# A change to a kernel

A Trainium2 kernel in Tile for eight cores. Each change is traced through the code before it is run; then its result is given, and at the end why.

## The inputs

From the reference program:

~~~python
D_MODEL = 1024
BATCH = 1
SEQ = 1024
DEPTH = 1
ML_WIDTH = D_MODEL // 2
ML_HEADS = 4
ML_HEAD_DIM = ML_WIDTH // ML_HEADS
ML_CHUNK = 128
G_WIDTH = D_MODEL // 4
G_HEADS = 4
G_HEAD_DIM = G_WIDTH // G_HEADS
G_CHUNK = 128
C_WIDTH = D_MODEL // 4
C_GROUPS = 4
CONV_WIDTH = 31
MIX_WIDTH = ML_WIDTH + G_WIDTH + C_WIDTH
P_IN = 4 * ML_WIDTH + 2 * ML_HEADS + 2 * G_WIDTH + 2 * C_WIDTH
N_EXPERTS = 16
N_GROUPS = 4
EXPERTS_PER_GROUP = N_EXPERTS // N_GROUPS
TOP_K = 2
D_EXPERT = D_MODEL // 2
DEEPNORM_ALPHA = (2.0 * DEPTH) ** 0.25
DEEPNORM_BETA = (8.0 * DEPTH) ** -0.25
LN_EPS = 1e-5
kernel_name = "hybrid_mlstm_gmlp_conv_groupmoe_deepnorm"
~~~

The reference program's inputs, by name, type and shape, before any split over the cores:

~~~text
x: bfloat16 [1, 1024, 1024]
w_in: bfloat16 [1, 1024, 3080]
b_in: bfloat16 [1, 3080]
mlstm_norm_w: bfloat16 [1, 512]
gmlp_norm_w: bfloat16 [1, 256]
gmlp_norm_b: bfloat16 [1, 256]
gmlp_ws: bfloat16 [1, 4, 128, 128]
gmlp_bs: bfloat16 [1, 4, 128]
conv_w: bfloat16 [1, 31, 256]
conv_b: bfloat16 [1, 256]
conv_norm_w: bfloat16 [1, 256]
conv_norm_b: bfloat16 [1, 256]
w_out: bfloat16 [1, 1024, 1024]
ln1_w: bfloat16 [1, 1024]
ln1_b: bfloat16 [1, 1024]
router_w: bfloat16 [1024, 16]
router_b: bfloat16 [16]
w_gate: bfloat16 [1, 16, 1024, 512]
w_up: bfloat16 [1, 16, 1024, 512]
w_down: bfloat16 [1, 16, 512, 1024]
ln2_w: bfloat16 [1, 1024]
ln2_b: bfloat16 [1, 1024]
~~~

## The kernel

This version passes the check below. Parts that the changes do not touch are left out, as marked.

~~~python
from concourse import bass, mybir
BF = mybir.dt.bfloat16
F32 = mybir.dt.float32
U32 = mybir.dt.uint32
I32 = mybir.dt.int32
ALU = mybir.AluOpType
ACTF = mybir.ActivationFunctionType
AX = mybir.AxisListType
ALPHA = 2.0 ** 0.25
GROUPS = [list(range(8))]
BIG = 1.0e30
def input_shard_spec():
    half = (None, None, None, "hbm")
    return {"w_gate": half, "w_up": half, "w_down": (None, None, "hbm", None)}
def bc(ap, shape):
    return ap.to_broadcast(shape)
def kernel(tc, ins, outs):
    build(tc, ins, outs, None)
def build(tc, ins, outs, stage):
# ... lines 20 to 22 left out
    lv = nc.vector.snap(pid_v // 2)
    pid_sp = nc.sync.partition_id()
    from contextlib import ExitStack
    ctx = ExitStack()
    with ctx:
        cst = ctx.enter_context(tc.sbuf_pool(name="cst", bufs=1))
        wk = ctx.enter_context(tc.sbuf_pool(name="wk", bufs=1))
        ps = ctx.enter_context(tc.psum_pool(name="ps", bufs=8))
        def psum(shape, dt=F32, name="ps"):
            return ps.tile(shape, dt, name=name, tag="ps")
        x = ins["x"][0]
# ... lines 34 to 91 stand in the diff
        gp.memset(idf[:], 0.0)
        gp.affine_select(out=idf[:], in_=idf[:], compare_op=ALU.not_equal, fill=1.0, base=0,
                         pattern=[[-1, 128]], channel_multiplier=1)
        nc.vector.tensor_copy(idb[:], idf[:])
        onesf = cst.tile([128, 128], F32, name="onesf")
        gp.memset(onesf[:], 1.0)
        triu = cst.tile([128, 128], F32, name="triu")
        gp.affine_select(out=triu[:], in_=onesf[:], compare_op=ALU.is_ge, fill=0.0, base=0,
                         pattern=[[1, 128]], channel_multiplier=-1)
        ntriu = cst.tile([128, 128], F32, name="ntriu")
        nc.vector.tensor_scalar_mul(ntriu[:], triu[:], -1.0)
        bigm = cst.tile([128, 128], F32, name="bigm")
        nc.vector.tensor_scalar(bigm[:], triu[:], -BIG, BIG, ALU.mult, ALU.add)
        onesb = cst.tile([1, 512], BF, name="onesb")
        nc.vector.memset(onesb[:], 1.0)
        one1 = cst.tile([1, 1], F32, name="one1")
        nc.vector.memset(one1[:], 1.0)
        cmk = cst.tile([128, 8, 8], F32, name="cmk")
        gp.memset(cmk[:], 1.0)
        gp.affine_select(out=cmk[:], in_=cmk[:], compare_op=ALU.is_ge, fill=0.0, base=-1,
                         pattern=[[1, 8], [-1, 8]], channel_multiplier=0)
        maskr = cst.tile([128, 1, 8], F32, name="maskr")
        nc.vector.tensor_copy(maskr[:], cmk[:, bass.ds(pid_v, 1), :])
        rst = cst.tile([128, 32], F32, name="rst")
        nc.vector.memset(rst[:], 1.0)
        nc.vector.memset(rst[:].rearrange("p (h r) -> p h r", r=8)[:, :, 0:1], 0.0)
        nhalf = cst.tile([128, 4], F32, name="nhalf")
        nc.vector.memset(nhalf[:], -0.5)
        iota16 = cst.tile([128, 16], F32, name="iota16")
        gp.iota(iota16[:], pattern=[[1, 16]], base=0, channel_multiplier=0,
                allow_small_or_imprecise_dtypes=True)
        def iota(shape, pattern, mult, base=0, dt=F32, name="io"):
            t = cst.tile(shape, dt, name=name)
            gp.iota(t[:], pattern=pattern, base=base, channel_multiplier=mult, allow_small_or_imprecise_dtypes=True)
            return t
        io128 = iota([128, 128], [[1, 128]], 0, dt=BF, name="io128")
        io8 = iota([128, 8], [[1, 8]], 0, name="io8")
        kio = iota([128, 11], [[1, 11]], 0, name="kio")
        sval = iota([128, 8], [[128, 8]], 1, name="sval")
        thr = iota([128, 11, 3], [[128, 11], [-128, 3]], 0, name="thr")
        thx = cst.tile([128, 11, 3], F32, name="thx")
# ... lines 133 to 143 stand in the diff
        for hf in range(2):
            pt = psum([128, 4, 160], BF)
            for j in range(4):
                k = hf * 4 + j
                nc.tensor.transpose(pt[:, j, 32:160], xo[:, k * 128:(k + 1) * 128], idb[:])
                nc.tensor.transpose(pt[:, j, 0:32], xh[:, k * 128:(k + 1) * 128], idb[0:32, 0:32])
            (nc.vector.tensor_copy if hf == 0 else nc.scalar.copy)(xT[:, hf * 4:hf * 4 + 4, :], pt[:])
        cwT = cst.tile([128, 2, 31], F32, name="cwT")
        wsT = cst.tile([128, 4, 128], BF, name="wsT")
        bsT = cst.tile([128, 4], F32, name="bsT")
        pt = psum([128, 2, 32], BF)
        for g in range(2):
            nc.tensor.transpose(pt[:, g, 0:31], cw_r[:, g * 128:(g + 1) * 128], idb[0:31, 0:31])
        nc.scalar.mul(cwT[:], pt[:, :, 0:31], 0.5)
        pt = psum([128, 512], BF)
        for h in range(4):
            nc.tensor.transpose(pt[:, h * 128:(h + 1) * 128], ws_r[:, h, :], idb[:])
        nc.vector.tensor_tensor(wsT[:], pt[:].rearrange("p (h t) -> p h t", h=4),
                                bc(triu[:].unsqueeze(1), [128, 4, 128]), ALU.mult)
        pt = psum([128, 4], BF)
        nc.tensor.transpose(pt[:, 0:4], bs_r[:], idb[0:4, 0:4])
# ... lines 165 to 172 stand in the diff
            for k in range(8):
# ... lines 174 to 181 stand in the diff
        nc.vector.scalar_tensor_tensor(nab[:], ifs[:, 4:8], -1.0, ifs[:, 4:8], ALU.mult, ALU.min)
        ex = wk.tile([128, 4], F32, name="ex")
        nc.scalar.activation(ex[:], nab[:], ACTF.Exp)
        ln = wk.tile([128, 4], F32, name="ln")
        nc.scalar.activation(ln[:], ex[:], ACTF.Ln, bias=1.0)
        lf = wk.tile([128, 4], F32, name="lf")
        nc.vector.scalar_tensor_tensor(lf[:], ifs[:, 4:8], 0.0, ln[:], ALU.min, ALU.subtract)
        pR = psum([128, 4, 128])
        for h in range(4):
            nc.tensor.matmul(pR[:, h, :], lhsT=bc(lf[:, h:h + 1], [128, 128]), rhs=ntriu[:], start=True, stop=False)
            nc.tensor.matmul(pR[:, h, :], lhsT=bc(ifs[:, h:h + 1], [128, 128]), rhs=idf[:], start=False, stop=True)
        pb = psum([128, 8])
# ... lines 194 to 197 left out
        R = wk.tile([128, 4, 128], F32, name="R", tag="RR")
        nc.scalar.copy(R[:], pR[:])
# ... lines 200 to 202 left out
        for h in range(4):
            nc.vector.tensor_tensor_scan(cm[:, h, :], R[:, h, :], R[:, h, :], -3.0e38, ALU.max, ALU.max)
        wls = wk.tile([128, 4], F32, name="wls")
        nc.vector.tensor_sub(wls[:], rcol[:], cm[:, :, 127])
        wl = wk.tile([128, 4], F32, name="wl")
        nc.scalar.activation(wl[:], wls[:], ACTF.Exp)
        mT = wk.tile([128, 4, 128], F32, name="mT", tag="MT")
        nc.vector.tensor_tensor(mT[:], cm[:], bc(bigm[:].unsqueeze(1), [128, 4, 128]), ALU.add)
        ET = wk.tile([128, 4, 128], F32, name="ET", tag="ET")
        for h in range(4):
            nc.scalar.activation(ET[:, h, :], mT[:, h, :], ACTF.Exp, bias=rcol[:, h:h + 1], scale=-1.0)
        prm = psum([128, 4])
        for h in range(4):
            nc.tensor.matmul(prm[:, h:h + 1], lhsT=cm[0:1, h, :], rhs=one1[:], start=True, stop=True)
        rmax = wk.tile([128, 4], F32, name="rmax")
        nc.vector.tensor_copy(rmax[:], prm[:])
        p_k = proj_tok(wk_, 0, 512, 512)
# ... lines 220 to 247 stand in the diff
            nc.tensor.transpose(pt[:, h, :], ksb[:, h * 128:(h + 1) * 128], idb[:])
        nc.vector.tensor_copy(kT[:], pt[:])
        p_q = psum([128, 4, 128])
        for h in range(4):
            nc.tensor.matmul(p_q[:, h, :], lhsT=brow[:, h * 128:(h + 1) * 128], rhs=onesb[:, 0:128],
                             start=True, stop=False)
            for k in range(8):
                nc.tensor.matmul(p_q[:, h, :], lhsT=wq_[:, k, h * 128:(h + 1) * 128], rhs=xT[:, k, 32:160],
                                 start=False, stop=(k == 7))
        qT = wk.tile([128, 4, 128], BF, name="qT")
        nc.scalar.copy(qT[:], p_q[:])
        pS = psum([128, 4, 128])
        for h in range(4):
# ... lines 261 to 273 stand in the diff
        nc.vector.bn_stats(bst[:], ug[:, 256:512])
        mv = wk.tile([128, 2], F32, name="mv")
        nc.vector.bn_aggr(mv[:], bst[:])
        rsg = rstd_of(mv[:, 1:2], 1e-5, 1, "rsg")
        z1 = wk.tile([128, 256], F32, name="z1", tag="RR")
        nc.vector.tensor_scalar(z1[:], ug[:, 256:512], mv[:, 0:1], rsg[:], ALU.subtract, ALU.mult)
        gp.tensor_tensor(z1[:], z1[:], gnw[:], ALU.mult)
        zb = wk.tile([128, 256], BF, name="zb")
        gp.tensor_tensor(zb[:], z1[:], gnb[:], ALU.add)
        pz = psum([128, 4, 64])
# ... lines 284 to 286 left out
        for h in range(4):
            nc.vector.scalar_tensor_tensor(hc[:, 512 + h * 64:512 + (h + 1) * 64], pz[:, h, :], bsT[:, h:h + 1],
                                           ug[:, h * 64:(h + 1) * 64], ALU.add, ALU.mult)
        cT = wk.tile([128, 2, 160], BF, name="cT")
        for g in range(2):
            pa = psum([128, 160])
            pbb = psum([128, 160])
            for (p, off) in ((pa, 0), (pbb, 256)):
                c0 = off + g * 128
                nc.tensor.matmul(p[:], lhsT=brow[:, 2568 + c0:2568 + c0 + 128], rhs=onesb[:, 0:160],
                                 start=True, stop=False)
                for k in range(8):
                    nc.tensor.matmul(p[:], lhsT=wc_[:, k, c0:c0 + 128], rhs=xT[:, k, :],
# ... lines 300 to 302 left out
            nc.vector.scalar_tensor_tensor(cT[:, g, :], th[:], 1.0, pa[:], ALU.add, ALU.mult)
            nc.vector.tensor_scalar(cT[:, g, 0:32], cT[:, g, 0:32], maskr[:, 0, 0:1], None, ALU.mult)
        pcv = psum([128, 256])
        for g in range(2):
            nc.tensor.matmul(pcv[:, g * 128:(g + 1) * 128], lhsT=onesb[:, 0:128],
                             rhs=cb_row[:, g * 128:(g + 1) * 128], start=True, stop=False)
            for j in range(31):
                nc.tensor.matmul(pcv[:, g * 128:(g + 1) * 128], lhsT=cT[:, g, 2 + j:130 + j],
                                 rhs=diag[:, g, j, :], start=False, stop=(j == 30))
        bst2 = wk.tile([128, 6], F32, name="bst2")
        nc.vector.bn_stats(bst2[:], pcv[:])
# ... lines 314 to 316 left out
        c1 = wk.tile([128, 256], F32, name="c1", tag="MT")
        nc.vector.tensor_scalar(c1[:], pcv[:], mv2[:, 0:1], rsc[:], ALU.subtract, ALU.mult)
        gp.tensor_tensor(c1[:], c1[:], cnw[:], ALU.mult)
        gp.tensor_tensor(c1[:], c1[:], cnb[:], ALU.add)
        c2 = wk.tile([128, 256], F32, name="c2", tag="ET")
        nc.scalar.activation(c2[:], c1[:], ACTF.Tanh, scale=0.5)
        nc.vector.tensor_scalar(c2[:], c2[:], 0.5, 0.5, ALU.mult, ALU.add)
        nc.vector.tensor_tensor(hc[:, 768:1024], c2[:], c1[:], ALU.mult)
        p_o = proj_tok(wo_, 0, 512, 1536)
        og = wk.tile([128, 512], F32, name="og")
# ... lines 327 to 333 stand in the diff
        nc.vector.tensor_tensor(gm[:], ag[:, :, 4:8].rearrange("p r h -> p h r"), mrb, ALU.mult)
        gsc = wk.tile([128, 32], F32, name="gsc")
        nc.vector.tensor_tensor_scan(gsc[:], rst[:], gm[:].rearrange("p h r -> p (h r)"), 0.0, ALU.mult, ALU.add)
        gsc3 = gsc[:].rearrange("p (h r) -> p h r", r=8)
        tot = gsc3[:, :, 7]
        nc.vector.tensor_tensor(am[:], ag[:, :, 0:4].rearrange("p r h -> p h r"), gsc3, ALU.subtract)
        nc.vector.tensor_tensor(am[:], am[:], bc(gsc3[:, :, 7:8], [128, 4, 8]), ALU.add)
        nc.vector.tensor_tensor(am[:], am[:], mrb, ALU.mult)
        pen = wk.tile([128, 1, 8], F32, name="pen")
        nc.vector.tensor_scalar(pen[:], maskr[:], BIG, -BIG, ALU.mult, ALU.add)
        nc.vector.tensor_tensor(am[:], am[:], bc(pen[:], [128, 4, 8]), ALU.add)
        M = wk.tile([128, 4], F32, name="M")
        nc.vector.reduce_max(M[:], am[:], axis=AX.X)
        nc.vector.tensor_tensor(M[:], M[:], tot, ALU.max)
        nc.vector.tensor_tensor(am[:], am[:], bc(M[:].unsqueeze(2), [128, 4, 8]), ALU.subtract)
        wt = wk.tile([128, 4, 8], F32, name="wt")
        nc.scalar.activation(wt[:], am[:], ACTF.Exp)
        mm = wk.tile([128, 4], F32, name="mm")
        nc.vector.tensor_tensor(mm[:], rmax[:], M[:], ALU.max)
        f12 = wk.tile([128, 3, 4], F32, name="f12")
        nc.vector.tensor_sub(f12[:, 0, :], rmax[:], mm[:])
# ... lines 355 to 370 stand in the diff
                    nc.tensor.matmul(pn[:, j, :], lhsT=qT[:, h, :], rhs=sst[:, r, h, :], start=(r == 0), stop=(r == 7))
            for j in range(2):
                h = hf * 2 + j
                nc.vector.scalar_tensor_tensor(num[:, h, :], pn[:, j, :], f12[:, 1, h:h + 1], nloc[:, h, :],
                                               ALU.mult, ALU.add)
        den = wk.tile([128, 4], F32, name="den")
        nc.vector.scalar_tensor_tensor(den[:], num[:, :, 128], -1.0, num[:, :, 128], ALU.mult, ALU.max)
        nc.vector.tensor_tensor(den[:], den[:], f12[:, 2, :], ALU.max)
        rden = wk.tile([128, 4], F32, name="rden")
        nc.vector.reciprocal(rden[:], den[:])
        bs4 = wk.tile([128, 4, 6], F32, name="bs4")
        mv4 = wk.tile([128, 4, 2], F32, name="mv4")
        for h in range(4):
            nc.vector.bn_stats(bs4[:, h, :], num[:, h, 0:128])
# ... lines 385 to 391 left out
        for h in range(4):
            nc.vector.tensor_scalar(ha[:, h, :], num[:, h, 0:128], mv4[:, h, 0:1], rs4[:, h:h + 1],
                                    ALU.subtract, ALU.mult)
        nc.vector.tensor_tensor(hc[:, 0:512], ha[:].rearrange("p h d -> p (h d)"), og[:], ALU.mult)
        hT = wk.tile([128, 8, 128], BF, name="hT", tag="XH")
        for hf in (1, 0):
            pt = psum([128, 4, 128], BF)
            for j in range(4):
                k = hf * 4 + j
                nc.tensor.transpose(pt[:, j, :], hc[:, k * 128:(k + 1) * 128], idb[:])
            (nc.vector.tensor_copy if hf == 0 else nc.scalar.copy)(hT[:, hf * 4:hf * 4 + 4, :], pt[:])
        x1 = wk.tile([128, 1024], F32, name="x1", tag="RT0")
        st1 = wk.tile([128, 2, 6], F32, name="st1")
        for n in range(2):
            py = psum([128, 512])
            for i, k in enumerate((4, 5, 6, 7, 0, 1, 2, 3)):
                nc.tensor.matmul(py[:], lhsT=hT[:, k, :], rhs=w_out[:, k, n * 512:(n + 1) * 512],
                                 start=(i == 0), stop=(i == 7))
            nc.vector.scalar_tensor_tensor(x1[:, n * 512:(n + 1) * 512], xo[:, n * 512:(n + 1) * 512], ALPHA, py[:],
                                           ALU.mult, ALU.add)
            nc.vector.bn_stats(st1[:, n, :], x1[:, n * 512:(n + 1) * 512])
        mv1 = wk.tile([128, 2], F32, name="mv1")
# ... lines 414 to 423 stand in the diff
        x1T = wk.tile([128, 8, 128], BF, name="x1T", tag="XH")
        for hf in range(2):
            pt = psum([128, 4, 128], BF)
            for j in range(4):
                k = hf * 4 + j
                nc.tensor.transpose(pt[:, j, :], x1b[:, k * 128:(k + 1) * 128], idb[:])
            (nc.vector.tensor_copy if hf == 0 else nc.scalar.copy)(x1T[:, hf * 4:hf * 4 + 4, :], pt[:])
        xall = tc.dram_tile([8, 128, 1024], BF, name="xall")
# ... lines 432 to 437 stand in the diff
            nc.tensor.matmul(pl[:], lhsT=x1T[:, k, :], rhs=rw[:, k, :], start=(k == 0), stop=(k == 7))
        sg = wk.tile([128, 16], F32, name="sg")
        nc.scalar.activation(sg[:], pl[:], ACTF.Exp, scale=-1.0)
        nc.vector.tensor_scalar(sg[:], sg[:], 1.0, None, ALU.add)
        nc.vector.reciprocal(sg[:], sg[:])
        sel = wk.tile([128, 4, 4], F32, name="sel")
        nc.vector.tensor_tensor(sel[:].rearrange("p a b -> p (a b)"), sg[:], rb[:], ALU.add)
        selp = sel[:].rearrange("p g (a b) -> p g a b", b=2)
        g3 = wk.tile([128, 4, 3], F32, name="g3")
        hi = wk.tile([128, 4, 2], F32, name="hi")
        nc.vector.tensor_tensor(g3[:, :, 0:2], selp[:, :, :, 0], selp[:, :, :, 1], ALU.add)
        nc.vector.tensor_tensor(hi[:], selp[:, :, :, 0], selp[:, :, :, 1], ALU.max)
        nc.vector.tensor_tensor(g3[:, :, 2:3], hi[:, :, 0:1], hi[:, :, 1:2], ALU.add)
        gsco = wk.tile([128, 4], F32, name="gsco")
        nc.vector.reduce_max(gsco[:], g3[:], axis=AX.X)
        gmx = wk.tile([128, 1], F32, name="gmx")
        nc.vector.reduce_max(gmx[:], gsco[:], axis=AX.X)
# ... lines 455 to 457 left out
        nc.vector.tensor_tensor_scan(ceq[:], eq[:], eq[:], 0.0, ALU.add, ALU.bypass)
        eqh = wk.tile([128, 4], F32, name="eqh")
        nc.vector.scalar_tensor_tensor(eqh[:], ceq[:], 1.0, eq[:], ALU.is_equal, ALU.mult)
        nc.vector.tensor_scalar(eq[:], eqh[:], BIG, -BIG, ALU.mult, ALU.add)
        nc.vector.tensor_tensor(sel[:], sel[:], bc(eq[:].unsqueeze(2), [128, 4, 4]), ALU.add)
# ... lines 463 to 471 left out
        nc.vector.scalar_tensor_tensor(oh[:], iota16[:], ixf[:, 1:2], oh[:], ALU.is_equal, ALU.add)
# ... lines 473 to 477 left out
        nc.vector.reduce_sum(gsum[:], gt, axis=AX.X)
# ... lines 479 to 481 left out
        with tc.collective(replica_groups=GROUPS, shared_outs=[gr[:]], sems=1) as cc:
            (rs,) = cc.sems
            inc = cc.remote_dma_broadcast_einops(gr[:], gtx[:], remote_sem=rs, repeat="R p f -> S p R f")
            cc.wait_inc(rs, inc, acquire=[gr[:]])
        ind = gr[:, :, 16:20].rearrange("p r g -> p g r")
        pc = psum([128, 2, 4, 8])
        nc.tensor.matmul(pc[:, 1], lhsT=onesf[:], rhs=ind, start=True, stop=True)
        nc.tensor.matmul(pc[:, 0], lhsT=triu[:], rhs=ind, start=True, stop=True)
        S = wk.tile([128, 32], F32, name="S")
        tots = wk.tile([128, 32], F32, name="tots")
        nc.vector.tensor_copy(tots[:], pc[:, 1].rearrange("p g r -> p (g r)"))
        nc.vector.tensor_tensor_scan(S[:], tots[:], tots[:], 0.0, ALU.add, ALU.bypass)
        q1 = wk.tile([128, 4, 8], F32, name="q1")
        q1f = q1[:].rearrange("p g r -> p (g r)")
        nc.vector.tensor_sub(q1f, S[:], tots[:])
        nc.vector.tensor_tensor(q1f, q1f, pc[:, 0].rearrange("p g r -> p (g r)"), ALU.add)
        nc.vector.scalar_tensor_tensor(q1[:], q1[:], -1.0, ind, ALU.add, ALU.mult)
        pos = wk.tile([128, 8], F32, name="pos")
        nc.vector.reduce_sum(pos[:], q1[:].rearrange("p g r -> p r g"), axis=AX.X)
        Bv = S[:].rearrange("p (g r) -> p g r", r=8)[:, 0:3, 7]
# ... lines 502 to 511 left out
        nc.vector.tensor_tensor(OHlo[:], bc(io128[:].unsqueeze(1), [128, 8, 128]),
                                bc(ub[:].unsqueeze(2), [128, 8, 128]), ALU.is_equal)
        gl = wk.tile([128, 8], F32, name="gl")
        grl = gr[:, :, 0:16].rearrange("p r (g l) -> p r g l", l=4)
        nc.vector.reduce_sum(gl[:], grl[:, :, :, bass.ds(lv, 1)].rearrange("p r g l -> p r (g l)"), axis=AX.X)
        nc.vector.tensor_scalar(gl[:], gl[:], 1.0 / ALPHA, None, ALU.mult)
# ... lines 518 to 520 left out
        nc.vector.tensor_sub(W4[:, :, 3], gl[:], W4[:, :, 2])
        OHhi = wk.tile([128, 8, 8], F32, name="OHhi")
        nc.vector.tensor_tensor(OHhi[:], bc(io8[:].unsqueeze(1), [128, 8, 8]),
                                bc(uf[:, 1].unsqueeze(2), [128, 8, 8]), ALU.is_equal)
        V = wk.tile([128, 8, 4, 8], BF, name="V")
        nc.vector.tensor_tensor(V[:], bc(OHhi[:].unsqueeze(2), [128, 8, 4, 8]),
                                bc(W4[:].unsqueeze(3), [128, 8, 4, 8]), ALU.mult)
        pinv = psum([128, 4, 8])
        for r in range(8):
            nc.tensor.matmul(pinv[:], lhsT=OHlo[:, r, :], rhs=V[:, r], start=(r == 0), stop=(r == 7))
        inv = wk.tile([128, 8], F32, name="inv")
# ... lines 532 to 541 stand in the diff
        nc.vector.memset(itf[:], 0.0)
        nc.vector.tensor_tensor(nb[:], thr[:], bc(Bv.unsqueeze(1), [128, 11, 3]), ALU.is_gt)
        til, grp = itf[:, 0, 0:11], itf[:, 1, 0:11]
        nc.vector.reduce_sum(grp, nb[:], axis=AX.X)
        nc.vector.tensor_sub(til, kio[:], grp)
        nc.vector.tensor_scalar(itf[:, 2, 0:11], til, 3.0, None, ALU.min)
        nc.vector.tensor_scalar(itf[:, 3, 0:11], til, -4.0, 0.0, ALU.add, ALU.max)
        iti = wk.tile([1, 4, 12], I32, name="iti")
        nc.vector.tensor_copy(iti[:], itf[0:1])
        fl = wk.tile([128, 2, 11], F32, name="fl")
        nc.vector.tensor_scalar(fl[:, 0], til, 3.5, None, ALU.is_lt)
# ... lines 553 to 555 left out
        nc.vector.tensor_tensor(gs[:], gs[:], pinv[:, 3], ALU.add)
        sg3 = wk.tile([128, 8, 3], F32, name="sg3")
        nc.vector.tensor_tensor(sg3[:], bc(sval[:].unsqueeze(2), [128, 8, 3]), bc(Bv.unsqueeze(1), [128, 8, 3]), ALU.is_ge)
        gid = wk.tile([128, 8], F32, name="gid")
        nc.vector.reduce_sum(gid[:], sg3[:], axis=AX.X)
        k1 = wk.tile([128, 11, 8], F32, name="k1")
        k2 = wk.tile([128, 11, 8], F32, name="k2")
        nc.vector.tensor_tensor(k1[:], bc(til.unsqueeze(2), [128, 11, 8]), bc(io8[:].unsqueeze(1), [128, 11, 8]), ALU.is_equal)
        nc.vector.tensor_tensor(k2[:], bc(grp.unsqueeze(2), [128, 11, 8]), bc(gid[:].unsqueeze(1), [128, 11, 8]), ALU.is_equal)
        nc.vector.tensor_tensor(k1[:], k1[:], k2[:], ALU.mult)
        nc.vector.tensor_tensor(k1[:], k1[:], bc(gs[:].unsqueeze(1), [128, 11, 8]), ALU.mult)
        gk = wk.tile([128, 11], F32, name="gk")
        nc.vector.reduce_sum(gk[:], k1[:], axis=AX.X)
        dsc = tc.dram_tile([128, 8], U32, name="dsc")
        nc.sync.dma_start(out=dsc, in_=idx[:])
# ... lines 571 to 578 stand in the diff
            for hf in range(2):
# ... lines 580 to 588 stand in the diff
            p = psum([128, 512])
            for k in range(8):
                nc.tensor.matmul(p[:], lhsT=xsT[:, bass.ds(tr, 1), k, :].squeeze(1),
                                 rhs=wgu[:, bass.ds(gr_, 1), k, :].squeeze(1), start=(k == 0), stop=(k == 7))
            sl = wk.tile([128, 256], F32, name="sl", tag="SL%d" % (i % 2))
            nc.scalar.activation(sl[:], p[:, 0:256], ACTF.Silu)
# ... lines 595 to 606 stand in the diff
                for j in range(2):
                    nc.tensor.matmul(py[:], lhsT=hdT[:, j, :],
                                     rhs=wd[:, bass.ds(gr_, 1), j, n * 512:(n + 1) * 512].squeeze(1),
                                     start=(j == 0), stop=(j == 1))
                pys.append(py)
            for half in range(2):
                if (half == 0 and i > 6) or (half == 1 and i < 4):
                    continue
                yt = yAB[half]
                dr = nc.vector.value_load(iti[0:1, 2 + half, i:i + 1], min_val=0, max_val=3)
                for n in range(2):
                    dst = yt[:, bass.ds(dr, 1), n * 512:(n + 1) * 512].squeeze(1)
                    if 4 <= i <= 6:
# ... lines 620 to 651 stand in the diff
                inc = cc.remote_dma_broadcast_einops(dst, ob[:], remote_sem=rs, repeat="R p f -> S p R f")
                cc.wait_inc(rs, inc, acquire=[dst])
        load_tile(0)
        load_tile(1)
        load_tile(2)
# ... lines 657 to 673 stand in the diff
~~~

## The check

Each version is built for the chip and then run in the instruction-level simulator with its race detector on. The run must end, and the outputs must be finite and agree with the reference within bounds. A version can fail by a data race, a semaphore race, a deadlock, NaN or inf, wrong values, a read of memory that it has not written, or a refusal by the build. The simulator fills memory that was never written with NaN and refuses most reads of bytes that still belong to an earlier tile. Tile gives a tile its slot at its first write; tiles of one tag take their slots in the order in which the code first writes them, while other ready work may be reordered; a deadlock over slots is found when the kernel is built.

## Change 1, to the kernel above

~~~diff
--- before.py
+++ after.py
@@ -34,58 +34,71 @@
         w_in = ins["w_in"][0].rearrange("(k p) c -> p k c", p=128)
         xo = wk.tile([128, 1024], BF, name="xo")
         xh = wk.tile([32, 1024], BF, name="xh", tag="XH")
+        brow = cst.tile([1, 3080], BF, name="brow")
+        cw_r = cst.tile([31, 256], BF, name="cw_r")
         nc.sync.dma_start(out=xo[:], in_=x[bass.ds(pid_sp * 128, 128), :])
         pv = nc.sync.snap((pid_sp * 128 + 992) % 1024)
+        nc.scalar.dma_start(out=brow[:], in_=ins["b_in"][:, :])
+        wif = wk.tile([128, 8, 8], BF, name="wif")
+        nc.scalar.dma_start(out=wif[:], in_=w_in[:, :, 2048:2056])
         nc.sync.dma_start(out=xh[:], in_=x[bass.ds(pv, 32), :])
-        brow = cst.tile([1, 3080], BF, name="brow")
-        nc.scalar.dma_start(out=brow[:], in_=ins["b_in"][:, :])
-        def wload(name, c0, c1):
-            t = wk.tile([128, 8, c1 - c0], BF, name=name, tag={"w3": "YA", "wo_": "YB"}[name])
-            nc.sync.dma_start(out=t[:], in_=w_in[:, :, c0:c1])
-            return t
-        w3 = wload("w3", 2048, 2568)
-        wkv = wk.tile([128, 2, 8, 512], BF, name="wkv", tag="A")
+        nc.scalar.dma_start(out=cw_r[:], in_=ins["conv_w"][0])
+        wk_ = wk.tile([128, 8, 512], BF, name="wk_", tag="A1")
+        wv_ = wk.tile([128, 8, 512], BF, name="wv_", tag="A2")
         wqc = wk.tile([128, 2, 8, 512], BF, name="wqc", tag="B")
-        wk_, wv_, wq_, wc_ = wkv[:, 0], wkv[:, 1], wqc[:, 0], wqc[:, 1]
-        for (t, c0) in ((wk_, 512), (wv_, 1024), (wq_, 0), (wc_, 2568)):
-            nc.sync.dma_start(out=t, in_=w_in[:, :, c0:c0 + 512])
-        wo_ = wload("wo_", 1536, 2048)
+        wq_, wc_ = wqc[:, 0], wqc[:, 1]
+        wgm = wk.tile([128, 8, 512], BF, name="wgm", tag="YB")
+        wo_ = wk.tile([128, 8, 512], BF, name="wo_", tag="A1")
         w_out = wk.tile([128, 8, 1024], BF, name="w_out", tag="D")
-        nc.sync.dma_start(out=w_out[:], in_=ins["w_out"][0].rearrange("(k p) c -> p k c", p=128))
-        cw_r = cst.tile([31, 256], BF, name="cw_r")
-        nc.scalar.dma_start(out=cw_r[:], in_=ins["conv_w"][0])
+        w_ov = ins["w_out"][0].rearrange("(k p) c -> p k c", p=128)
+        def wload(t, c0, n=512):
+            return nc.sync.dma_start(out=t, in_=w_in[:, :, c0:c0 + n])
+        wload(wk_[:], 512)
+        wload(wv_[:], 1024)
+        wload(wq_, 0)
+        late = [wload(wgm[:], 2056), wload(wc_, 2568), wload(wo_[:], 1536)]
+        late.append(nc.sync.dma_start(out=w_out[:, 4:8], in_=w_ov[:, 4:8]))
+        late.append(nc.sync.dma_start(out=w_out[:, 0:4], in_=w_ov[:, 0:4]))
         cb_row = cst.tile([1, 256], BF, name="cb_row")
         nc.scalar.dma_start(out=cb_row[:], in_=ins["conv_b"][:, :])
+        bs_r = cst.tile([4, 128], BF, name="bs_r")
+        nc.scalar.dma_start(out=bs_r[:], in_=ins["gmlp_bs"][0])
         ws_r = cst.tile([128, 4, 128], BF, name="ws_r")
         nc.scalar.dma_start(out=ws_r[:], in_=ins["gmlp_ws"][0].rearrange("h t s -> t h s"))
-        bs_r = cst.tile([4, 128], BF, name="bs_r")
-        nc.scalar.dma_start(out=bs_r[:], in_=ins["gmlp_bs"][0])
         rw = cst.tile([128, 8, 16], BF, name="rw")
         nc.scalar.dma_start(out=rw[:], in_=ins["router_w"].rearrange("(k p) e -> p k e", p=128))
         def bcast_load(name, ap, n, eng):
             t = cst.tile([128, n], BF, name=name)
-            eng.dma_start(out=t[:], in_=ap.partition_broadcast(128))
+            d = eng.dma_start(out=t[:], in_=ap.partition_broadcast(128))
+            late.append(d)
             return t
-        gnw = bcast_load("gnw", ins["gmlp_norm_w"][0], 256, nc.scalar)
-        gnb = bcast_load("gnb", ins["gmlp_norm_b"][0], 256, nc.scalar)
-        mnw = bcast_load("mnw", ins["mlstm_norm_w"][0], 512, nc.scalar)
-        cnw = bcast_load("cnw", ins["conv_norm_w"][0], 256, nc.scalar)
-        cnb = bcast_load("cnb", ins["conv_norm_b"][0], 256, nc.scalar)
-        rb = bcast_load("rb", ins["router_b"][:], 16, nc.scalar)
+        gnw = bcast_load("gnw", ins["gmlp_norm_w"][0], 256, nc.sync)
+        gnb = bcast_load("gnb", ins["gmlp_norm_b"][0], 256, nc.sync)
+        mnw = bcast_load("mnw", ins["mlstm_norm_w"][0], 512, nc.sync)
+        cnw = bcast_load("cnw", ins["conv_norm_w"][0], 256, nc.sync)
+        cnb = bcast_load("cnb", ins["conv_norm_b"][0], 256, nc.sync)
+        rb = bcast_load("rb", ins["router_b"][:], 16, nc.sync)
         l1w = bcast_load("l1w", ins["ln1_w"][0], 1024, nc.sync)
         l1b = bcast_load("l1b", ins["ln1_b"][0], 1024, nc.sync)
-        l2w = bcast_load("l2w", ins["ln2_w"][0], 1024, nc.sync)
-        l2b = bcast_load("l2b", ins["ln2_b"][0], 1024, nc.sync)
         lsp = nc.sync.snap(pid_sp // 2)
         wgu = wk.tile([128, 4, 8, 512], BF, name="wgu")
         wd = wk.tile([128, 4, 2, 1024], BF, name="wd")
         wgv = ins["w_gate"][0].rearrange("(g l) (k p) f -> g l p k f", l=4, p=128)
         wuv = ins["w_up"][0].rearrange("(g l) (k p) f -> g l p k f", l=4, p=128)
         wdv = ins["w_down"][0].rearrange("(g l) (k p) c -> g l p k c", l=4, p=128)
+        eloads = []
         for g in range(4):
-            nc.sync.dma_start(out=wgu[:, g, :, 0:256], in_=wgv[g, bass.ds(lsp, 1)].squeeze(0))
-            nc.sync.dma_start(out=wgu[:, g, :, 256:512], in_=wuv[g, bass.ds(lsp, 1)].squeeze(0))
-            nc.sync.dma_start(out=wd[:, g], in_=wdv[g, bass.ds(lsp, 1)].squeeze(0))
+            eloads.append(nc.sync.dma_start(out=wgu[:, g, :, 0:256], in_=wgv[g, bass.ds(lsp, 1)].squeeze(0)))
+            eloads.append(nc.sync.dma_start(out=wgu[:, g, :, 256:512], in_=wuv[g, bass.ds(lsp, 1)].squeeze(0)))
+        for g in range(4):
+            eloads.append(nc.sync.dma_start(out=wd[:, g], in_=wdv[g, bass.ds(lsp, 1)].squeeze(0)))
+        l2w = bcast_load("l2w", ins["ln2_w"][0], 1024, nc.sync)
+        l2b = bcast_load("l2b", ins["ln2_b"][0], 1024, nc.sync)
+        def gate(dmas, after):
+            for d in dmas:
+                tc.add_manual_dep(d.ins, after.ins.name,
+                                  mybir.DependencyInfo(mybir.DependencyClass.Sync, mybir.DependencyReason.DATA),
+                                  reason="load order")
         gp = nc.gpsimd
         idf = cst.tile([128, 128], F32, name="idf")
         idb = cst.tile([128, 128], BF, name="idb")
@@ -133,11 +146,19 @@
         nc.vector.tensor_scalar(thx[:], thr[:], 1024.0, 0.5, ALU.is_ge, ALU.mult)
         nc.vector.tensor_add(thr[:], thr[:], thx[:])
         W4 = cst.tile([128, 8, 4], F32, name="W4")
+        fold = cst.tile([128, 4, 64], BF, name="fold")
+        nc.vector.tensor_copy(fold[:].rearrange("p b (e a) -> p b e a", a=16)[:, 0, 0, :], idf[:, 0:16])
+        for j in range(1, 8):
+            nc.vector.tensor_add(fold[:, 0, 0:16], fold[:, 0, 0:16], idf[:, j * 16:(j + 1) * 16])
+        nc.vector.memset(fold[:, 0, 16:64], 0.0)
+        nc.vector.memset(fold[:, 1:4, :], 0.0)
+        for b in range(1, 4):
+            nc.vector.tensor_copy(fold[:, b, b * 16:(b + 1) * 16], fold[:, 0, 0:16])
         gp.iota(W4[:, :, 0:1], pattern=[[0, 8], [0, 1]], base=0, channel_multiplier=1, allow_small_or_imprecise_dtypes=True)
         gp.iota(W4[:, :, 1:2], pattern=[[1, 8], [0, 1]], base=0, channel_multiplier=0, allow_small_or_imprecise_dtypes=True)
         def rstd_of(var_ap, eps, n, name):
             t = wk.tile([128, n], F32, name=name)
-            gp.tensor_scalar(t[:], var_ap, eps, None, ALU.add)
+            nc.vector.tensor_scalar(t[:], var_ap, eps, None, ALU.add)
             gp.tensor_tensor(t[:], t[:], nhalf[:, 0:n], ALU.pow)
             return t
         xT = wk.tile([128, 8, 160], BF, name="xT")
@@ -165,8 +186,10 @@
         nc.scalar.copy(bsT[:], pt[:])
         diag = wk.tile([128, 2, 31, 128], BF, name="diag", tag="C")
         for g in range(2):
-            gp.tensor_tensor(diag[:, g], bc(idb[:].unsqueeze(1), [128, 31, 128]),
-                             bc(cwT[:, g, :].unsqueeze(2), [128, 31, 128]), ALU.mult)
+            for j0 in range(0, 31, 8):
+                n = min(8, 31 - j0)
+                gp.tensor_tensor(diag[:, g, j0:j0 + n], bc(idb[:].unsqueeze(1), [128, n, 128]),
+                                 bc(cwT[:, g, j0:j0 + n].unsqueeze(2), [128, n, 128]), ALU.mult)
         def proj_tok(wt, c0, n, b0):
             p = psum([128, n])
             nc.tensor.matmul(p[:], lhsT=onesb[:, 0:128], rhs=brow[:, b0:b0 + n], start=True, stop=False)
@@ -174,8 +197,8 @@
                 nc.tensor.matmul(p[:], lhsT=xT[:, k, 32:160], rhs=wt[:, k, c0:c0 + n],
                                  start=False, stop=(k == 7))
             return p
-        p_if = proj_tok(w3, 0, 8, 2048)
-        p_g = proj_tok(w3, 8, 512, 2056)
+        nc.scalar.preload_act_table_set("natural_log_exp_and_others")
+        p_if = proj_tok(wif, 0, 8, 2048)
         ifs = wk.tile([128, 8], F32, name="ifs")
         nc.vector.tensor_copy(ifs[:], p_if[:])
         nab = wk.tile([128, 4], F32, name="nab")
@@ -220,28 +243,36 @@
         ksb = wk.tile([128, 512], BF, name="ksb")
         nc.scalar.mul(ksb[:], p_k[:], 128.0 ** -0.5)
         p_v = proj_tok(wv_, 0, 512, 1024)
-        vx = wk.tile([128, 4, 129], BF, name="vx")
-        nc.vector.memset(vx[:, :, 128:129], 1.0)
+        vx = wk.tile([128, 4, 130], BF, name="vx")
+        nc.vector.memset(vx[:, :, 128:130], 1.0)
         nc.scalar.copy(vx[:, :, 0:128], p_v[:].rearrange("p (h d) -> p h d", h=4))
-        wvx = wk.tile([128, 4, 129], BF, name="wvx")
-        nc.vector.tensor_tensor(wvx[:], vx[:], bc(wl[:].unsqueeze(2), [128, 4, 129]), ALU.mult)
-        snd = wk.tile([128, 532], BF, name="snd")
-        sndv = snd[:, 0:516].rearrange("p (h d) -> p h d", h=4)
+        wvx = wk.tile([128, 4, 130], BF, name="wvx")
+        nc.vector.tensor_tensor(wvx[:], vx[:], bc(wl[:].unsqueeze(2), [128, 4, 130]), ALU.mult)
+        snd = wk.tile([128, 536], BF, name="snd")
+        sndv = snd[:, 0:520].rearrange("p (h d) -> p h d", h=4)
         for hf in range(2):
-            pc = psum([128, 2, 129])
+            pc = psum([128, 2, 130])
             for j in range(2):
                 h = hf * 2 + j
                 nc.tensor.matmul(pc[:, j, :], lhsT=ksb[:, h * 128:(h + 1) * 128], rhs=wvx[:, h, :],
                                  start=True, stop=True)
             nc.vector.tensor_copy(sndv[:, hf * 2:hf * 2 + 2, :], pc[:])
-        sc8 = snd[:, 516:532].bitcast(F32)
+        sc8 = snd[:, 520:536].bitcast(F32)
         nc.vector.tensor_add(sc8[:, 0:4], bg[:, 4:8], cm[:, :, 127])
         nc.vector.tensor_copy(sc8[:, 4:8], bg[:, 4:8])
-        st = wk.tile([128, 8, 532], BF, name="st", tag="YA")
+        gmark = wk.tile([1, 8], F32, name="gmark")
+        def after_send(m, send):
+            tc.add_manual_dep(m.ins, send.name, NOSYNC, reason="after the send")
+        NOSYNC = mybir.DependencyInfo(mybir.DependencyClass.NoSync, mybir.DependencyReason.DATA)
+        st = wk.tile([128, 8, 536], BF, name="st", tag="YA")
         with tc.collective(replica_groups=GROUPS, shared_outs=[st[:]], sems=1) as cc:
             (rs,) = cc.sems
             inc = cc.remote_dma_broadcast_einops(st[:], snd[:], remote_sem=rs, repeat="R p f -> S p R f")
+            send = nc.cur_bb.bb.instructions[-1]
+            mark = gp.memset(gmark[:, 0:1], 0.0)
+            after_send(mark, send)
             cc.wait_inc(rs, inc, acquire=[st[:]])
+        gate(late, mark)
         kT = wk.tile([128, 4, 128], BF, name="kT")
         pt = psum([128, 4, 128], BF)
         for h in range(4):
@@ -261,13 +292,14 @@
             nc.tensor.matmul(pS[:, h, :], lhsT=kT[:, h, :], rhs=qT[:, h, :], start=True, stop=True)
         PT = wk.tile([128, 4, 128], BF, name="PT")
         nc.vector.tensor_tensor(PT[:], pS[:], ET[:], ALU.mult)
-        nloc = wk.tile([128, 4, 129], F32, name="nloc")
+        nloc = wk.tile([128, 4, 130], F32, name="nloc")
         for hf in range(2):
-            pn = psum([128, 2, 129])
+            pn = psum([128, 2, 130])
             for j in range(2):
                 h = hf * 2 + j
                 nc.tensor.matmul(pn[:, j, :], lhsT=PT[:, h, :], rhs=vx[:, h, :], start=True, stop=True)
             nc.scalar.copy(nloc[:, hf * 2:hf * 2 + 2, :], pn[:])
+        p_g = proj_tok(wgm, 0, 512, 2056)
         ug = wk.tile([128, 512], F32, name="ug", tag="XH")
         nc.scalar.activation(ug[:], p_g[:], ACTF.Gelu_apprx_tanh)
         bst = wk.tile([128, 6], F32, name="bst")
@@ -327,7 +359,7 @@
         nc.scalar.activation(og[:], p_o[:], ACTF.Tanh, scale=0.5)
         nc.vector.tensor_scalar(og[:], og[:], 0.5, 0.5, ALU.mult, ALU.add)
         gp.tensor_tensor(og[:], og[:], mnw[:], ALU.mult)
-        ag = st[:, :, 516:532].bitcast(F32)
+        ag = st[:, :, 520:536].bitcast(F32)
         am = wk.tile([128, 4, 8], F32, name="am")
         gm = wk.tile([128, 4, 8], F32, name="gm")
         mrb = bc(maskr[:], [128, 4, 8])
@@ -355,16 +387,19 @@
         nc.vector.tensor_sub(f12[:, 1, :], M[:], mm[:])
         nc.vector.scalar_tensor_tensor(f12[:, 2, :], bg[:, 0:4], -1.0, mm[:], ALU.mult, ALU.subtract)
         nc.scalar.activation(f12[:], f12[:], ACTF.Exp)
-        sst = wk.tile([128, 8, 4, 129], BF, name="sst", tag="C")
-        stv = st[:, :, 0:516].rearrange("p r (h d) -> p r h d", h=4)
-        for h in range(4):
-            eng = nc.vector if h < 2 else nc.gpsimd
-            eng.tensor_tensor(sst[:, :, h, :], stv[:, :, h, :],
-                              bc(wt[:, h, :].unsqueeze(2), [128, 8, 129]), ALU.mult)
-        num = wk.tile([128, 4, 129], F32, name="num")
-        nc.vector.tensor_tensor(nloc[:], nloc[:], bc(f12[:, 0, :].unsqueeze(2), [128, 4, 129]), ALU.mult)
+        sst = wk.tile([128, 8, 4, 130], BF, name="sst", tag="C")
+        stv = st[:, :, 0:520].rearrange("p r (h d) -> p r h d", h=4)
+        gp.tensor_tensor(sst[:, :, 3, :], stv[:, :, 3, :], bc(wt[:, 3, :].unsqueeze(2), [128, 8, 130]), ALU.mult)
+        for h in range(3):
+            for r in range(8):
+                if h < 2:
+                    nc.vector.tensor_scalar(sst[:, r, h, :], stv[:, r, h, :], wt[:, h, r:r + 1], None, ALU.mult)
+                else:
+                    nc.scalar.mul(sst[:, r, h, :], stv[:, r, h, :], wt[:, h, r:r + 1])
+        num = wk.tile([128, 4, 130], F32, name="num")
+        nc.vector.tensor_tensor(nloc[:], nloc[:], bc(f12[:, 0, :].unsqueeze(2), [128, 4, 130]), ALU.mult)
         for hf in range(2):
-            pn = psum([128, 2, 129])
+            pn = psum([128, 2, 130])
             for j in range(2):
                 h = hf * 2 + j
                 for r in range(8):
@@ -414,10 +449,10 @@
         nc.vector.bn_aggr(mv1[:], st1[:].rearrange("p a b -> p (a b)"))
         rs1 = rstd_of(mv1[:, 1:2], 1e-5, 1, "rs1")
         x1b = wk.tile([128, 1024], BF, name="x1b", tag="XB")
-        nc.vector.tensor_scalar(x1[:], x1[:], mv1[:, 0:1], rs1[:], ALU.subtract, ALU.mult)
-        nc.vector.tensor_tensor(x1[:], x1[:], l1w[:], ALU.mult)
-        nc.vector.tensor_tensor(x1[:], x1[:], l1b[:], ALU.add)
-        nc.vector.tensor_copy(x1b[:], x1[:])
+        for n in range(2):
+            c = slice(n * 512, (n + 1) * 512)
+            nc.vector.scalar_tensor_tensor(x1[:, c], x1[:, c], mv1[:, 0:1], l1w[:, c], ALU.subtract, ALU.mult)
+            nc.vector.scalar_tensor_tensor(x1b[:, c], x1[:, c], rs1[:], l1b[:, c], ALU.mult, ALU.add)
         if stage == "x1":
             store_debug(nc, out, x1b)
             return
@@ -432,6 +467,10 @@
         with tc.collective(replica_groups=GROUPS, shared_outs=[xall], sems=1) as cc:
             (rs,) = cc.sems
             inc = cc.remote_dma_broadcast_einops(xall, x1b[:], remote_sem=rs, repeat="R p f -> S R p f")
+            send = nc.cur_bb.bb.instructions[-1]
+            mark = gp.memset(gmark[:, 1:2], 0.0)
+            after_send(mark, send)
+            gate(eloads[4:], mark)
             cc.wait_inc(rs, inc, acquire=[xall])
         pl = psum([128, 16])
         for k in range(8):
@@ -532,10 +571,10 @@
         nc.vector.tensor_copy(inv[:], pinv[:, 0])
         idx = wk.tile([128, 8], U32, name="idx")
         nc.vector.scalar_tensor_tensor(idx[:], pinv[:, 1], 128.0, inv[:], ALU.mult, ALU.add)
-        xs = wk.tile([128, 8, 1024], BF, name="xs", tag="A")
+        xsh = [wk.tile([128, 4, 1024], BF, name="xs%d" % i, tag="A%d" % (i + 1)) for i in range(2)]
         xrows = xall.rearrange("r p f -> (r p) f")
         for t in range(8):
-            gp.indirect_dma_start(out=xs[:, t, :], out_offset=None, in_=xrows,
+            gp.indirect_dma_start(out=xsh[t // 4][:, t % 4, :], out_offset=None, in_=xrows,
                                   in_offset=bass.IndirectOffsetOnAxis(ap=idx[:, t:t + 1], axis=0))
         nb = wk.tile([128, 11, 3], F32, name="nb")
         itf = wk.tile([128, 4, 12], F32, name="itf")
@@ -571,8 +610,7 @@
         idx2 = wk.tile([128, 8], U32, name="idx2")
         dv = dsc.rearrange("(r a) t -> t a r", a=16)
         for t in range(8):
-            p0 = (t // 4) * 64 + t % 4
-            nc.sync.dma_start(out=idx2[p0:p0 + 61:4, :], in_=dv[t])
+            nc.sync.dma_start(out=idx2[t * 16:(t + 1) * 16, :], in_=dv[t])
         xsT = wk.tile([128, 8, 8, 128], BF, name="xsT", tag="D")
         yAB = [wk.tile([128, 4, 1024], BF, name="yA", tag="YA"), wk.tile([128, 4, 1024], BF, name="yB", tag="YB")]
         def load_tile(t):
@@ -580,9 +618,9 @@
                 pt = psum([128, 4, 128], BF)
                 for j in range(4):
                     k = hf * 4 + j
-                    nc.tensor.transpose(pt[:, j, :], xs[:, t, k * 128:(k + 1) * 128], idb[:])
+                    nc.tensor.transpose(pt[:, j, :], xsh[t // 4][:, t % 4, k * 128:(k + 1) * 128], idb[:])
                 (nc.vector.tensor_copy if hf == 0 else nc.scalar.copy)(xsT[:, t, hf * 4:hf * 4 + 4, :], pt[:])
-            nc.vector.tensor_scalar(yAB[t // 4][:, t % 4, :], xs[:, t, :], 0.125, None, ALU.mult)
+            nc.vector.tensor_scalar(yAB[t // 4][:, t % 4, :], xsh[t // 4][:, t % 4, :], 0.125, None, ALU.mult)
         def gate_up(i):
             tr = nc.tensor.value_load(iti[0:1, 0, i:i + 1], min_val=max(0, i - 3), max_val=min(i, 7))
             gr_ = nc.tensor.value_load(iti[0:1, 1, i:i + 1], min_val=0, max_val=3)
@@ -595,12 +633,14 @@
             hd = wk.tile([128, 256], BF, name="hd", tag="HD%d" % (i % 2))
             nc.vector.scalar_tensor_tensor(hd[:], sl[:], gk[:, i:i + 1], p[:, 256:512], ALU.mult, ALU.mult)
             return hd, gr_
-        def down(i, hd, gr_):
+        def turn(i, hd, gr_):
             pt = psum([128, 2, 128], BF)
             for j in range(2):
                 nc.tensor.transpose(pt[:, j, :], hd[:, j * 128:(j + 1) * 128], idb[:])
             hdT = wk.tile([128, 2, 128], BF, name="hdT", tag="HT%d" % (i % 2))
             nc.scalar.copy(hdT[:], pt[:])
+            return hdT, gr_
+        def down(i, hdT, gr_):
             pys = []
             for n in range(2):
                 py = psum([128, 512])
@@ -620,32 +660,34 @@
                         nc.vector.scalar_tensor_tensor(dst, pys[n][:], fl[:, half, i:i + 1], dst, ALU.mult, ALU.add)
                     else:
                         nc.vector.tensor_tensor(dst, pys[n][:], dst, ALU.add)
-        orr = wk.tile([128, 8, 1024], BF, name="orr", tag="A")
+        orr = wk.tile([128, 8, 1024], BF, name="orr", tag="C")
         def finish_half(half):
-            yr = wk.tile([64, 8, 1024], BF, name="yr%d" % half, tag="C" if half else "B")
+            yr = wk.tile([128, 4, 1024], BF, name="yr%d" % half, tag="A1" if half else "B")
             with tc.collective(replica_groups=GROUPS, shared_outs=[yr[:]], sems=1) as cc:
                 (rs,) = cc.sems
                 inc = cc.remote_dma_broadcast_einops(yr[:], yAB[half][:], remote_sem=rs,
-                                                     rearrange="R (S a) b c -> S (a b) R c")
+                                                     rearrange="R (S a) b c -> S (R a) b c")
                 cc.wait_inc(rs, inc, acquire=[yr[:]])
-            r2 = wk.tile([64, 1024], F32, name="r2%d" % half, tag="RT%d" % half)
             st2 = wk.tile([64, 2, 6], F32, name="st2%d" % half)
+            pys = []
             for n in range(2):
                 py = psum([64, 512])
-                for r in range(8):
-                    nc.tensor.matmul(py[:], lhsT=idb[0:64, 0:64], rhs=yr[:, r, n * 512:(n + 1) * 512],
-                                     start=(r == 0), stop=(r == 7))
-                nc.vector.tensor_scalar(r2[:, n * 512:(n + 1) * 512], py[:], ALPHA, None, ALU.mult)
-                nc.vector.bn_stats(st2[:, n, :], r2[:, n * 512:(n + 1) * 512])
+                for b in range(4):
+                    nc.tensor.matmul(py[:], lhsT=fold[:, b, :], rhs=yr[:, b, n * 512:(n + 1) * 512],
+                                     start=(b == 0), stop=(b == 3))
+                nc.vector.bn_stats(st2[:, n, :], py[:])
+                pys.append(py)
             mvz = wk.tile([64, 2], F32, name="mvz%d" % half)
             nc.vector.bn_aggr(mvz[:], st2[:].rearrange("p a b -> p (a b)"))
             rs2 = wk.tile([64, 1], F32, name="rs2%d" % half)
-            gp.tensor_scalar(rs2[:], mvz[:, 1:2], 1e-5, None, ALU.add)
+            nc.vector.tensor_scalar(rs2[:], mvz[:, 1:2], 1e-5 / (ALPHA * ALPHA), None, ALU.add)
             gp.tensor_tensor(rs2[:], rs2[:], nhalf[0:64, 0:1], ALU.pow)
+            r2 = wk.tile([64, 1024], F32, name="r2%d" % half, tag="RT%d" % half)
             ob = wk.tile([64, 1024], BF, name="ob%d" % half, tag="HC" if half else "XB")
-            nc.vector.tensor_scalar(r2[:], r2[:], mvz[:, 0:1], rs2[:], ALU.subtract, ALU.mult)
-            nc.vector.tensor_tensor(r2[:], r2[:], l2w[0:64], ALU.mult)
-            nc.vector.tensor_tensor(ob[:], r2[:], l2b[0:64], ALU.add)
+            for n in range(2):
+                c = slice(n * 512, (n + 1) * 512)
+                nc.vector.scalar_tensor_tensor(r2[:, c], pys[n][:], mvz[:, 0:1], l2w[0:64, c], ALU.subtract, ALU.mult)
+                nc.vector.scalar_tensor_tensor(ob[:, c], r2[:, c], rs2[:], l2b[0:64, c], ALU.mult, ALU.add)
             dst = orr[half * 64:half * 64 + 64]
             with tc.collective(replica_groups=GROUPS, shared_outs=[dst], sems=1) as cc:
                 (rs,) = cc.sems
@@ -657,17 +699,21 @@
         prev = None
         for i in range(11):
             cur = gate_up(i)
-            if i + 3 < 8:
-                load_tile(i + 3)
             if prev is not None:
                 down(i - 1, *prev)
                 if i - 1 == 6:
                     finish_half(0)
-            prev = cur
+            if i + 3 < 8:
+                load_tile(i + 3)
+            prev = turn(i, *cur)
         down(10, *prev)
         finish_half(1)
+        sc = []
         for R in range(8):
-            gp.indirect_dma_start(out=out[0], out_offset=bass.IndirectOffsetOnAxis(ap=idx2[:, R:R + 1], axis=0),
-                                  in_=orr[:, R, :], in_offset=None)
+            d = gp.indirect_dma_start(out=out[0], out_offset=bass.IndirectOffsetOnAxis(ap=idx2[:, R:R + 1], axis=0),
+                                      in_=orr[:, R, :], in_offset=None)
+            for o in sc:
+                tc.declare_no_dep(d.ins, o.ins, reason="rows are distinct")
+            sc.append(d)
 def store_debug(nc, out, t):
     nc.sync.dma_start(out=out[0, 0:128, :], in_=t[:])
~~~

### Trace

1. The hunks in order.
   - Loads: `brow`, `cw_r` move up; `wif` [128,8,8] and `wgm` (tag YB) replace `w3`; `wkv` becomes `wk_` (A1) and `wv_` (A2); `wo_` moves to A1. `late` and `eloads` collect DMAs, and `gate` adds edges.
   - Constants: `fold` [128,4,64]. `rstd_of` adds on VectorE. `diag` is built in pieces.
   - Table preload; `proj_tok(wif, 0, 8, 2048)`; `p_g` moves behind `nloc`.
   - Widths 129 to 130, `snd`/`st` 532 to 536, statistics at 520:536. `gmark`, the marks and the gates.
   - `sst` is scaled by 8 small ops per head for three heads. LayerNorm 1 is fused.
   - `xs` splits into `xsh` on A1/A2; `idx2` rows are relaid.
   - `down` splits into `turn` and `down`; `load_tile(i + 3)` moves behind `down`.
   - `orr` goes to C, `yr` becomes [128,4,1024] on B/A1 with a new rearrange. LayerNorm 2 reads PSUM. The scatters get `declare_no_dep`.

2. Column split. `wif` holds columns 2048:2056, bias offset 2048, n=8. `wgm` loads 2056 with n=512, to 2568, and `proj_tok(wgm, 0, 512, 2056)` matches it. `wc_` starts at 2568. No column is lost.

3. Slots, one buffer per tag.
   - A1: `wk_`, `wo_`, `xs0`, `yr1`. `wo_`'s first write waits for the `p_k` matmuls, which need `wk_`, `xT` and `brow`, none behind `wo_`. `xs0` waits for `p_o`. `yr1` waits for `load_tile(3)`, done at i=0.
   - A2: `wv_`, `xs1`. B: `wqc`, `yr0`. C: `diag`, `sst`, `orr`; `sst`'s last reader is the `pn` loop. YA: `st`, `yA`. YB: `wgm`, `yB`.
   - Each predecessor's last reader precedes the successor's first write in code, with no return edge.

4. Can the gates close a cycle? The helper `after_send` passes the memset as first argument and the send's name second with reason "after the send", so the first waits for the second. `gate` therefore makes each late load wait for a memset traced later.
   - Does the first send need a late load? It needs `snd`, hence `wk_`, `wv_`, `wif`, `bg`, `cm` and `brow`. `late` holds `wgm`, `wc_`, `wo_`, `w_out` and the broadcast rows, first used at `p_g`, at `gp.tensor_tensor(z1[:]...gnw` and later. `wq_` shares a tile with `wc_`, but its load is ungated and its reader `p_q` follows the send.
   - The second gate takes `eloads[4:]`: `wgu` groups 2 and 3 and all of `wd`, read only in `gate_up` and `down`. The second send needs `x1b`, hence `l1w`, `l1b`, `w_out`, all released by the first mark. The graph is acyclic. `NOSYNC` is bound before the first call of `after_send`.
   - A mark may run before its send has finished; that changes only load timing, since every consumer keeps its own data dependency.
   - Whether the builder accepts an edge to a later instruction, or a memset inside the collective block, is not shown by the printed lines.

5. Width 130. `vx[:, :, 128:130]` is memset to 1.0, so column 129 duplicates the denominator and is initialised through `wvx`, `snd`, `sst` and `num`. The denominator still reads column 128. 4·130=520, and 520+16=536. The bitcast begins at byte 1040, and `st` rows are 1072 bytes; both divide by 4. PSUM tiles [128,2,130] take 1040 bytes, inside one 2 KiB bank.

6. `sst`. Heads 0 and 1 run on VectorE, 2 on ScalarE, 3 on GpSimd. All write SBUF, disjoint `[.., h, :]` slices. `wt[:, h, r:r+1]` is a [128,1] fp32 scalar. The Trainium skill's ScalarE page allows a per-partition pointer as scale, so `nc.scalar.mul` with that operand is legal for the engine. All 32 slices are written before the `pn` matmuls.
   `diag` pieces start at 0, 8, 16, 24 with n = 8, 8, 8, 7, summing to 31.

7. LayerNorm 1: `(x1 - mean) * l1w`, then times `rs1` plus `l1b` into `x1b`, the same formula. The printed later code uses only `x1b`. `rstd_of`'s add on VectorE feeds a GpSimd pow; Tile orders the two.

8. Expert loop.
   - i=0: tiles 0,1,2 are loaded; `gate_up(0)` reads tile 0; tile 3 loads; `turn(0)` returns `(hdT, gr_)`.
   - i=1: `gate_up(1)` reads at most tile 1; `down(0, *prev)` updates `yA`; then tile 4 loads.
   - i=4: `down(3)` touches only half 0 (`i < 4` skips half 1); tile 7 loads.
   - i=5: `down(4)` touches `yB`. Could a zero-weighted update hit an unwritten slot? Slots 0 to 3 of `yB` were written at i=1..4, so no NaN.
   - i=7: `down(6)` then `finish_half(0)`; `yA` is final, as half 0 is skipped for i>6. After the loop `down(10)` takes the right tuple. Tags HD and HT alternate by parity, and each reader precedes the next reuse.

9. Return path. The source is partition 16S+a, block b. `"R (S a) b c -> S (R a) b c"` puts it at partition 16R+a, block b: 8·16=128, matching `yr`. Does `fold` sum the right rows? `fold[:, 0, 0:16]` is the sum of eight 16-column pieces of the identity, so row p has a one at column p mod 16. The zeros are written next, then copies go to `b*16:(b+1)*16`. Output row is 16b+a, summed over R. Block t%4 of half t//4 thus lands at 64(t//4)+16(t%4)+a = 16t+a. `idx2[t*16:(t + 1) * 16]` holds `dv[t][a, r]`, the token at slot (16r+a, t). The layouts agree, and t=7 ends at 128. The bf16 adds in `fold` produce only exact zeros and ones.

10. LayerNorm 2. The old input was ALPHA·py. Normalising py with eps/ALPHA² gives the same value. Each VectorE instruction has one PSUM tensor and `l2w` or `r2` from SBUF, within the one-PSUM-input rule. Both `py` tiles stay live, 2 of 8 banks, and nothing they need comes from a later PSUM tile.

11. Scatters. Eight indirect DMAs write `out[0]` with no order between them. Do rows repeat? `q1` ranks each token inside its group plus the preceding totals, and the one-hot inverse fills 1024 slots, so `idx` is a permutation. `idx2[:, R]` for R=0..7 partitions it; no byte is written twice. The Trainium skill's DMA page requires a scatter's indices to be unique within one DMA and gives no order on a queue; disjoint rows need none. Whether the detector looks at actual rows or at the whole output is not printed. The declaration does not remove the dependencies on `orr` or `idx2`.

12. Space. Growth is `fold` 512, `wif` 128, `st` 64, `gmark` 32, about 736 bytes. A splits 16384 into two of 8192; C already had to hold the former `yr1` at 16384. Several sizes and tags (`cm`, `ha`, `OHlo`) are in left-out lines, so no total can be formed.
    The table preload names the set that contains both exp and ln; it does not alter results if the call is accepted.

13. Weighing. No fault follows from the printed lines. The riskiest new access is the set of eight unordered scatters, closed by the permutation in `idx` and the matching `idx2[t*16:(t + 1) * 16, :]`. Next is the gating by later memsets, closed by the acyclic needs in step 4. Residual risk lies in builder acceptance, space and the detector's view of indirect writes. The forecast is that the version passes.

Verdict before the run: it passes the check (chance of passing: 73 in 100).

### Result

The version passed the check.

## Why change 1 passed

A near version deadlocked:

~~~text
concourse.bass_interp.DeadlockException: Deadlock detected!
Core 0, ins I-125, InstDMACopy from kernel.py::54 deadlocked waiting for instruction I-385, InstMemset from kernel.py::271 to complete in instruction I-125
Core 0, ins I-126, InstDMACopy from kernel.py::54 deadlocked waiting for instruction I-385, InstMemset from kernel.py::271 to complete in instruction I-126
Core 0, ins I-128, InstDMACopy from kernel.py::59 deadlocked waiting for instruction I-385, InstMemset from kernel.py::271 to complete in instruction I-128
Core 0, ins I-129, InstDMACopy from kernel.py::60 deadlocked waiting for instruction I-385, InstMemset from kernel.py::271 to complete in instruction I-129
[cut]
~~~

From that version to this one (the hunks that bear on the fault; 3 others are left out):

~~~diff
--- before.py
+++ after.py
@@ -44,15 +44,16 @@
         nc.sync.dma_start(out=xh[:], in_=x[bass.ds(pv, 32), :])
         nc.scalar.dma_start(out=cw_r[:], in_=ins["conv_w"][0])
-        wkv = wk.tile([128, 2, 8, 512], BF, name="wkv", tag="A")
+        wk_ = wk.tile([128, 8, 512], BF, name="wk_", tag="A1")
+        wv_ = wk.tile([128, 8, 512], BF, name="wv_", tag="A2")
         wqc = wk.tile([128, 2, 8, 512], BF, name="wqc", tag="B")
-        wk_, wv_, wq_, wc_ = wkv[:, 0], wkv[:, 1], wqc[:, 0], wqc[:, 1]
-        wgm = wk.tile([128, 8, 512], BF, name="wgm", tag="YA")
-        wo_ = wk.tile([128, 8, 512], BF, name="wo_", tag="YB")
+        wq_, wc_ = wqc[:, 0], wqc[:, 1]
+        wgm = wk.tile([128, 8, 512], BF, name="wgm", tag="YB")
+        wo_ = wk.tile([128, 8, 512], BF, name="wo_", tag="A1")
         w_out = wk.tile([128, 8, 1024], BF, name="w_out", tag="D")
         w_ov = ins["w_out"][0].rearrange("(k p) c -> p k c", p=128)
         def wload(t, c0, n=512):
             return nc.sync.dma_start(out=t, in_=w_in[:, :, c0:c0 + n])
-        wload(wk_, 512)
-        wload(wv_, 1024)
+        wload(wk_[:], 512)
+        wload(wv_[:], 1024)
         wload(wq_, 0)
         late = [wload(wgm[:], 2056), wload(wc_, 2568), wload(wo_[:], 1536)]
~~~

The easiest place to break is the first gate. `gate(late, mark)` holds the load of `wgm` until the memset `mark`, and `after_send(mark, send)` holds that memset behind the send. The send pushes into `st` (tag YA) on every core, so it needs that slot free.

What keeps this open is `wgm = wk.tile([128, 8, 512], BF, name="wgm", tag="YB")`. `st` is then the first tenant of YA, and `yA` takes the slot only later. `wo_` moves to A1, where its slot waits only for the `p_k` matmuls; these read the ungated `wk_`. Its load is also held by the gate.

The near version put `wgm` in YA. `st` then waits for `p_g`, the reader of `wgm`. `p_g` waits for the load, the load for the memset, the memset for the send, and the send for `st`.

The message shows the gated side: I-125, I-126, I-128 and I-129, all `InstDMACopy`, wait for I-385, an `InstMemset`. Counted from the hunk header, line 54 of the near version is the `return` in `wload`, and lines 59 and 60 load the halves of `w_out`, so these are late loads; the memset that they wait for is then `mark`. The link through `st` is not in the uncut lines and is read from the tags. That program was stopped when it was built, where a deadlock over slots is found.

The deciding rule comes from the code's tags and the check's slot text: one buffer per tag, and a tile that follows another in a slot waits for the earlier tile's readers. A repeat broadcast being a push is a settled fact of the tools.

On a chip. No chip run of this version is shown, and a pass in the simulator leaves that open.

The trace in hindsight. The forecast was right. Steps 3 and 4 decided it, but the closure is partial: step 3 lists `st` first in YA, while step 4 tests only the data the send reads and never the slot of `st`, where the near version broke.

Step 3 is false in "Each predecessor's last reader precedes the successor's first write in code": `wload(wo_[:], 1536)` is written before `p_k = proj_tok(wk_, 0, 512, 512)`. The wait is harmless because `p_k` needs nothing gated.

Step 10 is false in "Each VectorE instruction has one PSUM tensor and `l2w` or `r2` from SBUF": `bn_stats` reads `py` alone, the first `scalar_tensor_tensor` reads `pys[n]` and `l2w`, and the second reads `r2` and `l2b` with no PSUM tensor. The one-PSUM-input rule still holds.

The pass settles the doubts about edges to a later memset, the preload, space and the scatter declaration, for the checker only. Steps 4, 11 and 12 left these open.

To carry over. When loads are held behind a collective send, check the slot of the send's destination as well as its source data: no earlier tile of that tag may be filled by a held load.
